# A change to a kernel

A Trainium2 kernel in raw Bass. Each change is traced through the code before it is run; then its result is given, and at the end why.

## The inputs

From the reference program:

~~~python
D_MODEL = 1024
BATCH = 1
SEQ = 256
DEPTH = 2
N_META = 16
D_ATTN = 512
D_REC = 512
D_MIX = D_ATTN + D_REC
ATTN_HEADS = 4
ATTN_HEAD_DIM = 64
V_HEAD_DIM = 2 * ATTN_HEAD_DIM
ROPE_DIM = ATTN_HEAD_DIM // 4
ROPE_THETA = 500000.0
REC_BLOCKS = 8
REC_BLOCK_DIM = D_REC // REC_BLOCKS
CONV_WIDTH = 4
LRU_C = 8.0
D_FF = -(-8 * D_MODEL // (3 * 256)) * 256
Q_BLOCK = 128
EPS = 1e-6
N_IN = 3 * D_ATTN + 2 * D_REC
GRID_W = 64
CTX_LEN = 256
NEG_INF = -1e30
MIX_WIDTH = D_MODEL
A_GROUPS = 4
A_CHUNK = 128
A_WIDTH = MIX_WIDTH // 2
A_GDIM = A_WIDTH // A_GROUPS
B_HEADS = 8
B_WIDTH = MIX_WIDTH - A_WIDTH
B_HDIM = B_WIDTH // B_HEADS
NA_ROWS = 8
NA_COLS = 16
NA_QCB = NA_COLS
NA_KCB = 2 * NA_COLS
C_HEADS = 16
C_KV_HEADS = 4
C_HDIM = D_MODEL // C_HEADS
C_QBLOCK = 128
ROPE_THETA_2 = 10000.0
D_FF_2 = 2816
CONV_W = 3
N_EVEN = (DEPTH + 1) // 2
N_ODD = DEPTH // 2
IN_AB = 2 * A_WIDTH + 3 * B_WIDTH
IN_C = (C_HEADS + 2 * C_KV_HEADS) * C_HDIM
_drawn_inputs = setup_inputs
def setup_inputs(seed=0):
    out = dict(first_inputs(seed))
    for name, value in second_inputs(seed + 1).items():
        if name != "x":
            out[name + "_2"] = value
    return out
def setup_inputs(seed=0):
    import zlib
    import numpy as np
    out = dict(_drawn_inputs(seed))
    spreads = {}
    factors = {'q_norm_g': 5.636,
     'k_norm_g': 4.985,
     'lambda_q2': 4.035,
     'subln_g': 3.866,
     'b_rg': 8.0,
     'b_ig': 8.0,
     'rec_norm_g': 3.589,
     'norm_ffn_g': 3.559,
     'a_b_s_2': 46.448,
     'a_v_g_2': 64.0,
     'b_rpb_2': 64.0,
     'c_q_g_2': 64.0,
     'c_k_g_2': 64.0,
     'conv_b_2': 52.867,
     'ctx_2': 3.201,
     'c_ctx_2': 3.305,
     'b_ada_2': 8.0,
     'norm_g_2': 6.278}
    for name, (base, spread) in spreads.items():
        noise = np.random.default_rng([zlib.crc32(name.encode()), seed]).standard_normal(out[name].shape)
        drawn = base * np.exp(spread * noise) if base else spread * noise
        out[name] = __import__('jax').numpy.asarray(drawn.astype(out[name].dtype))
    for name, factor in factors.items():
        out[name] = (out[name] * factor).astype(out[name].dtype)
    return out
~~~

## The kernel

This version passes the check below. Parts that the changes do not touch are left out, as marked.

~~~python
import math
from contextlib import ExitStack
import numpy as np
import concourse.bass as bass
from concourse import mybir
F32 = mybir.dt.float32
F32R = mybir.dt.float32r
ACT = mybir.ActivationFunctionType
ALU = mybir.AluOpType
AX_X = mybir.AxisListType.X
P = 128
D = 1024
KD = D // P
META = 16
SEQ = 256
# ... lines 16 to 98 left out
def program(nc, hT, ctxT, params, lamv, wgate, wsb, rpb, c_both, c_first, c_second,
            w_in1, w_out1, w_gu1, w_dn1, w_ada, w_in2, w_out2, w_qkv, w_outc, w_up2, w_dn2, out):
    ctx = ExitStack()
    with ctx:
# ... lines 103 to 105 left out
        def S(name):
            if name not in sems:
                sems[name] = ctx.enter_context(nc.semaphore(name))
            return sems[name]
# ... lines 110 to 123 left out
        tmp = sb("tmp", 5120)
# ... lines 125 to 136 left out
        XH, XL = tiles(XH_t, 0, KD, 512), tiles(XL_t, 0, KD, 512)
        XHf = tiles(XH_t.bitcast(F32), 0, KD, 512)
# ... lines 139 to 159 left out
        def modc(l, vec, what, k):
            c = ((l * 2 + vec) * 5 + what) * 8 + k
# ... lines 162 to 172 left out
        class Linear:
            def __init__(self, kind, src, n, T, rhs, ready, dst=None, tile0=0, kt=KD, ada=0, layer=0, x0=0, held=0, parts=None,
# ... lines 175 to 177 left out
                self.x0 = x0
                self.parts, self.lead, self.tail = parts, lead, None
                self.ahead = 4 if lead and len(parts) < len(lead.halves) else 0
# ... lines 181 to 252 left out
        XV = (XH, XL)
# ... lines 254 to 265 left out
        plan = []
        class AdaSlots:
            def __init__(self, n):
# ... lines 269 to 271 left out
                plan.append(("ada", self))
# ... lines 273 to 275 left out
        class Norm:
            def __init__(self, kind, l, T, src, groups, alone=False, own=0):
# ... lines 278 to 287 left out
                self.xr0 = take("x_ready", KD * G if kind == "pre" else 0)
# ... lines 289 to 296 left out
            def value(self, name, k, v=0):
                return {"n_sq": self.q0 + k + 1, "n_acc": self.a0 + k,
                        "n_xn": self.xn[v] + k + 1 if v < len(self.xn) else 0, "n_hi": self.h0 + v * KD + k + 1,
                        "x_ready": self.xr0 + v * KD + k + 1, "post": self.p0 + v * KD // 2 + k + 1}[name]
        class Joint:
            def __init__(self, l, what, l_next, front, chunk, writer):
                self.writer, writer.tail = writer, self
                T = self.T = writer.T
                self.halves = [(v, SEQ * v, (l, v, what), (l_next, v, front), (chunk, v)) for v in range(T // SEQ)]
                V = len(self.halves)
                self.n = take("joint", 1)
# ... lines 308 to 311 left out
                self.f0 = take("j_hn", 4 * V)
                self.xr0 = take("x_ready", 4 * V)
                self.x0 = take("j_x", 8 * V)
                self.host, self.at, self.after = None, {}, {}
                plan.append(("joint", self))
# ... lines 317 to 326 left out
            def high(self, v, p):
                return "j_x", self.x0 + 8 * v + 2 * p + 1
            def ready(self, v):
                return lambda k: ("x_ready", self.xr0 + 4 * v + k // 2 + 1)
        def ffn(l, T, kind, w_up, w_dn, dst, ready, held=0, ada=0, mods=None, parts=None, lead=None):
            for hf in range(2):
# ... lines 333 to 335 left out
                plan.append(("linear", up))
                if hf == 0:
                    first_up = up
                    plan.append(("turn", l))
                elif mods:
                    plan.append(("mods", mods))
# ... lines 342 to 344 left out
                plan.append(("linear", dn))
            return first_up, dn
        def tiles_ready(n, v=None):
            v = len(n.groups) - 1 if v is None else v
            return lambda k: ("x_ready", n.value("x_ready", k, v))
        def all_ready():
            v = total["x_ready"]
            return lambda k: ("x_ready", v)
        def norm(writers, *a):
# ... lines 354 to 358 left out
            plan.append(("norm", n))
            return n
        writers = []
        for l in range(2):
            n = norm(writers, "pre", l, T1, H1, [(0, T1, ("mixg", l), None)])
            rdy = tiles_ready(n)
            for tile0, n in ((0, 2), (4, 2), (8, 6)):
# ... lines 366 to 370 left out
                plan.append(("linear", a))
            plan.append(("mix1", l))
            x0 = take("x_ready", 5)
            T, HV, skip = ((T1, H1, 0), (SEQ, H2, META))[l]
            first = linear("add", w_out1[l], 2, T, XV, lambda k, x0=x0: ("x_ready", x0 + (k + 2 if k < 4 else 1)), dst=HV,
                           x0=skip)
            first.early, first.order = [4, 5, 6, 7], [0, 1, 2, 3]
            plan.append(("linear", first))
            held = AdaSlots(8)
            rest = linear("add", w_out1[l], 2, T, XV, all_ready(), dst=HV, tile0=4, x0=skip)
            plan.append(("linear", rest))
# ... lines 382 to 386 left out
        for l in range(2):
            both = [(0, SEQ, (l, 0, A_MIX), (0, 0)), (SEQ, T2, (l, 1, A_MIX), (0, 1))]
            T = T2 if l == 0 else SEQ
            if l == 0:
# ... lines 391 to 396 left out
                plan.append(("linear", w))
                for tile0, n, step in ((16, 2, 0), (8, 4, 4)):
                    rest = linear("copy", w_in2, n, T2, XV, rdy, dst=prj2, tile0=tile0)
                    rest.beside = ("gmlp", step)
                    plan.append(("linear", rest))
                plan.append(("mix2", 0))
                mixed = lambda k: ("g_ready", k + 1) if k < 4 else ("a_low", 2 * (k - 3))
            else:
# ... lines 405 to 411 left out
                plan += [("linear", q), ("linear", q2), ("linear", kv)]
                plan.append(("mix3", 0))
                plan.append(("mods", (1, 2, 5)))
                mixed = lambda k: ("a_low", 8 + k + 1)
            w = linear("copy", w_out2 if l == 0 else w_outc, 4, T, XV, mixed, dst=YV)
            plan.append(("linear", w))
            w.after = ("a_low", 8)
            j = Joint(l, G_MIX, l, A_FFN, 24, w)
            up, last = ffn(l, T, "conv", w_up2, w_dn2, YV, None, held=(6, 4)[l], ada=(5, 0)[l],
                           mods=(1, 5, 6) if l else (1, 0, 2), lead=j,
                           parts=[(a, a + SEQ, j.ready(v)) for v, a, *_ in j.halves])
# ... lines 423 to 428 left out
        plan.append(("update", (last_post, 0, None)))
# ... lines 430 to 443 left out
        j_m, j_hn, j_xf = ([tiles(tmp, c + 512 * j, 2, SEQ) for j in range(2)] for c in (3584, 1536, 2560))
# ... lines 445 to 447 left out
        def joint_rows(b, V):
            return PB[:, 3 if b else 0, 64 * V * b:64 * V * (b + 1)]
# ... lines 450 to 516 left out
        def value_bank(rows=slice(0, P)):
# ... lines 518 to 556 left out
        def _(sp):
# ... lines 558 to 564 left out
            def ada_load(slot, r):
                b, q = divmod(slot, 4)
# ... lines 567 to 581 left out
            for idx, (what, L) in enumerate(plan):
                if what == "ada":
                    for n in range(L.n):
                        ada_load(L.first + n, L.raw0 + n)
                if what == "linear":
                    if L.lru and L.lru[1] == 4:
                        if L.lru[0]:
                            sp.wait_ge(S("n_sum"), plan[idx - 3][1].index + 1)
# ... lines 590 to 607 left out
        def _(pe):
# ... lines 609 to 618 left out
            def ada_sums(slot, r):
                b, q = divmod(slot, 4)
# ... lines 621 to 636 left out
            def out_early(L, o):
                s, oo = divmod(o, 2)
                pe.wait_ge(raw_done[L.chunk(s, oo)[0] % RAW], L.split(0, s, oo))
                w = L.place(s, oo)
                for k in L.early:
                    c = w + k * P
                    for m, (W, X) in enumerate(((WH_t, XH), (WH_t, XL), (WL_t, XH))):
                        pe.matmul(PA[:, (L.b0 + o) % 4, 0:L.T], W[:, c:c + P], X[:, k, L.x0:L.x0 + L.T],
                                  start=(k == L.early[0] and m == 0), stop=False)
            def linear_pe(L):
# ... lines 647 to 652 left out
                def body(i, s):
# ... lines 654 to 657 left out
                    for oo in range(L.outs):
# ... lines 659 to 674 left out
                        for n, k in enumerate(L.order):
# ... lines 676 to 679 left out
                            for m, (W, X) in enumerate(((WH_t, hi), (WH_t, lo), (WL_t, hi))):
                                mm = pe.matmul(PA[:, (L.b0 + o) % 4, 0:T], W[:, c:c + P], X[:, k, L.x0:L.x0 + T],
# ... lines 682 to 759 left out
            def joint_pe(J):
                V = len(J.halves)
                def add(x, b, nb, start, stop):
                    for j in range(4):
                        mm = pe.matmul(PB[32 * j:32 * j + 32, 3 if b else 0, 64 * V * b:64 * V * (b + nb)].rearrange(
                            "p (s h t) -> p s h t", s=nb, h=V), ones[:, 0:32],
# ... lines 766 to 777 left out
                for r in range(2):
                    keep_busy(PA[:, 0, :], (1, 3)[r])
                    pe.wait_ge(S("j_rc"), 3 * J.n + 2 * r + 1)
                    for j in range(4):
                        one = ident[:, 32 * j:32 * j + 1].to_broadcast([P, P])
                        mm = pe.matmul(quarter(PB[:, (0, 3)[r], 0:J.T], j), one,
                                       j_r[r][:, 0:64 * V].rearrange("p (h t) -> p h t", h=V), start=True, stop=True)
                    mm.then_inc(S("j_sum"), 1)
                norm_slots_pe(J, "end")
            def norm_pe(n):
# ... lines 788 to 813 left out
                for j in range(4):
                    r = slice(32 * j, 32 * j + 32)
# ... lines 816 to 822 left out
            def lru_gates(l, half):
# ... lines 824 to 832 left out
                for i in (2 * half, 2 * half + 1):
                    for g in range(2):
                        w = slice((g * 4 + i) * P, (g * 4 + i + 1) * P)
# ... lines 836 to 847 left out
            def spread_quarters(g):
                for i in range(4):
                    for j in range(4):
                        for c in range(2):
                            r, x = slice(32 * j, 32 * j + 32), 32 * j + 8 * i + 4 * c
# ... lines 853 to 890 left out
            def mix1_pe(l):
# ... lines 892 to 914 left out
                def scores(u):
                    if u >= 2:
                        pe.wait_ge(S("at_m"), 9 * l + u - 1)
                    for c in range(2):
                        r = slice(64 * c, 64 * c + 64)
                        ps = PA[:, 2 * (u % 2) + c, :]
                        if u:
                            h, qb = divmod(u - 1, 2)
# ... lines 923 to 983 left out
                pe.wait_ge(S("x_ready"), out.ready(4)[1])
# ... lines 985 to 1000 left out
            def attend_pe(second, n, scores, keys, value, beside):
# ... lines 1002 to 1011 left out
                def values(v):
# ... lines 1013 to 1016 left out
                    for j, kb in enumerate(blocks):
                        for c in range(2):
                            mm = pe.matmul(value_bank(slice(64 * c, 64 * c + 64)), value(v, c, kb),
# ... lines 1020 to 1064 left out
            def mix2_pe(before):
# ... lines 1066 to 1071 left out
                def scores(p):
                    i, b = divmod(p, 4)
# ... lines 1074 to 1076 left out
                    for c in range(2):
                        r = slice(64 * c, 64 * c + 64)
# ... lines 1079 to 1099 left out
            def spread_heads(n):
                pe.wait_ge(S("m3_rows"), turn_of[n] + 1)
                for j in range(4):
                    r = slice(32 * j, 32 * j + 32)
# ... lines 1104 to 1147 left out
            def mix3_pe(before):
# ... lines 1149 to 1155 left out
                def scores(p):
                    j, b = divmod(p, 2)
# ... lines 1158 to 1161 left out
                    for c in range(2):
                        r = slice(64 * c, 64 * c + 64)
# ... lines 1164 to 1172 left out
            for what, x in plan:
                if what == "linear":
                    linear_pe(x)
                    before = x
                elif what == "norm":
                    norm_pe(x)
                elif what == "joint":
                    joint_pe(x)
                elif what in ("turn", "mods"):
                    ada_turn()
                elif what == "mix1":
                    mix1_pe(x)
                elif what == "mix2":
                    mix2_pe(before)
                elif what == "mix3":
                    mix3_pe(before)
        @block.vector
        def _(dve):
# ... lines 1191 to 1195 left out
            def split_lo(L, i, s, q):
# ... lines 1197 to 1199 left out
                dve.tensor_tensor(WL_t[:, w:w + L.cols], RAWV[:, r % RAW, part * UNIT:part * UNIT + L.cols],
                                  WHf[:, w:w + L.cols], ALU.subtract).then_inc(raw_done[r % RAW], L.units)
# ... lines 1202 to 1225 left out
            def linear_dve(L):
                T, st = L.T, L.step
                def hidden_low(i, s, prod):
                    dve.wait_ge(S("hid_hi"), L.h0 + s + 1 + i * st)
                    k = s + i * st
                    dve.tensor_tensor(AL[:, k, 0:T], prod, AHf[:, k, 0:T], ALU.subtract).then_inc(S("hid"), 1)
# ... lines 1232 to 1322 left out
                        if not final:
                            splits(1)
                        hidden_low(i, s, a)
                        if final:
                            splits(0)
                            splits(1)
                    if L.lru:
                        lru_dve(L.lru[0], L.lru[1] + s)
                m = max(L.n - L.lag, 0)
                repeat(dve, m, L.step, body, L.loop)
                for s in range(m, L.n):
                    body(0, s)
            def norm_dve(n):
                T = n.T
                if n.alone:
                    for k in range(1, KD):
                        accumulate(n, k)
                dve.wait_ge(S("n_rt"), n.r0 + 1)
                dve.reciprocal(root[:, 0:T // 4], root[:, 0:T // 4]).then_inc(S("n_rc"), 1)
                if deferred:
                    split_lo(*deferred.pop(0))
                if n.index == 0:
                    dve.wait_ge(S("gain_loaded"), 16)
                dve.wait_ge(S("n_cp"), n.r0 + 1)
                if n.kind == "post":
                    return
                def scale(v, k):
                    a, b, gain, _ = n.groups[v]
                    if k >= 4:
                        dve.wait_ge(S("x_ready"), n.value("x_ready", k - 4, v))
                    g = pcol(gain, k) if isinstance(gain[0], str) else modc(*gain, k)
                    dve.scalar_tensor_tensor(scaled(a, b, k), n.src[:, k, a:b], g, rt[:, a:b], ALU.mult,
                                             ALU.mult).then_inc(S("n_xn"), 1)
                def low(v, k):
                    a, b, _, shift = n.groups[v]
                    dve.wait_ge(S("n_hi"), n.value("n_hi", k, v))
                    if shift is None:
                        ins = dve.tensor_tensor(XL[:, k, a:b], scaled(a, b, k), XHf[:, k, a:b], ALU.subtract)
                    else:
                        ins = dve.scalar_tensor_tensor(XL[:, k, a:b], scaled(a, b, k), shiftc(n.l, shift, k),
                                                       XHf[:, k, a:b], ALU.add, ALU.subtract)
                    ins.then_inc(S("x_ready"), 1)
                for v in range(len(n.groups)):
                    for k in range(KD + 2):
                        if k < KD:
                            scale(v, k)
                        if k == 1:
                            low(v, 0)
                        elif k >= 3:
                            low(v, k - 2)
                        if n.index == 0 and k in (3, 7, 8, 9):
                            split_lo(lins[0], 0, *head[max(k - 6, 0)])
                    while deferred:
                        split_lo(*deferred.pop(0))
            def joint_dve(J):
                V = len(J.halves)
                g0, w = 2 * J.n, 64 * V
                updated = {}
                r, r2, t = (x[:, 0:w] for x in j_r)
                dve.wait_ge(S("j_rt"), g0 + 1)
                dve.reciprocal(r, r).then_inc(S("j_rc"), 1)
                def product(g):
                    v, p = divmod(g, 4)
                    link(dve.tensor_tensor(j_m[g % 2], YV[:, 2 * p:2 * p + 2, SEQ * v:SEQ * v + SEQ], joint_root(0, v),
                                           ALU.mult))
                def update(g):
                    v, p = divmod(g, 4)
                    h = H2[:, 2 * p:2 * p + 2, SEQ * v:SEQ * v + SEQ]
                    count[0] += 1
                    updated[g] = count[0]
                    dve.tensor_tensor(h, h, j_m[g % 2], ALU.add).then_inc(S("dve_chain"), 1)
                def normed(g):
                    v, p = divmod(g, 4)
# ... lines 1396 to 1406 stand in the diff
                link(dve.scalar_tensor_tensor(t, joint_rows(1, V), 2.0, t, ALU.mult, ALU.add))
                link(dve.tensor_tensor(t, t, r, ALU.mult))
                link(dve.tensor_tensor(t, t, arow[:, 0:w], ALU.add))
                dve.tensor_scalar(arow[:, 0:w], t, 0.0, None, ALU.max).then_inc(S("j_rc"), 1)
                dve.wait_ge(S("j_sum"), 4 * J.n + 3)
                product(0)
                dve.wait_ge(S("j_rt"), g0 + 2)
                dve.reciprocal(r2, r2).then_inc(S("j_rc"), 1)
                update(0)
                dve.wait_ge(S("j_sum"), 4 * J.n + 4)
# ... lines 1417 to 1424 stand in the diff
                    if g > 4 and ahead:
                        split_lo(*ahead.pop(0))
                    if g + 1 < 4 * V:
                        product(g + 1)
# ... lines 1429 to 1435 stand in the diff
            def update_dve(n, v):
                a, b, gain, _ = n.groups[v]
                for p in range(KD // 2 + 1):
                    if p < KD // 2:
                        if p >= 2:
                            dve.wait_ge(S("post"), n.value("post", p - 2, v))
                        for k in (2 * p, 2 * p + 1):
                            dve.scalar_tensor_tensor(scaled(a, b, k), n.src[:, k, a:b], modc(*gain, k), rt[:, a:b],
                                                     ALU.mult, ALU.mult).then_inc(S("n_xn"), 1)
                    if p:
                        k = 2 * p - 2
                        dve.wait_ge(S("n_xn"), n.value("n_xn", k + 1, v))
                        x = a // SEQ * 4 + k % 4
                        dve.tensor_tensor(H2[:, k:k + 2, a:b], H2[:, k:k + 2, a:b], xnq[:, x:x + 2, :],
                                          ALU.add).then_inc(S("post"), 1)
            def columns_dve():
                dve.wait_ge(S("par_loaded"), 32)
                for j in range(4):
                    a = 4608 + j * 128
                    last = dve.tensor_tensor_reduce(tmp[:, 4416:4480], tmp[:, a:a + 64], tmp[:, a + 64:a + 128], 1.0, 0.0,
                                                    ALU.mult, ALU.add, lsum[:, j:j + 1])
                    link(last)
                dve.tensor_scalar(cqg8, pcol("cqg"), 0.125, None, ALU.mult).then_inc(S("lam_dot"), 1)
                for l in range(2):
                    li = 0.8 - 0.6 * math.exp(-0.3 * l)
                    dve.tensor_scalar(gsub[:, l:l + 1], pcol(("subg", l)), 1.0 - li, None, ALU.mult)
                dve.wait_ge(S("lam_exp"), 1)
                for l in range(2):
                    li = 0.8 - 0.6 * math.exp(-0.3 * l)
                    dve.scalar_tensor_tensor(nlam[:, l:l + 1], lsum[:, 2 * l + 1:2 * l + 2], -li,
                                             lsum[:, 2 * l:2 * l + 1], ALU.add, ALU.subtract)
                dve.wait_ge(S("lru_exp"), 1)
                e, z, z2, p = (sc[:, 8 * j:8 * j + 8] for j in range(4))
                link(dve.tensor_scalar(z, e, 2.0, None, ALU.add))
                link(dve.reciprocal(z, z))
                link(dve.tensor_tensor(z, z, e, ALU.mult))
                link(dve.tensor_tensor(z2, z, z, ALU.mult))
                link(dve.tensor_scalar(p, z2, 1.0 / 17, None, ALU.mult))
                for c in (15, 13, 11, 9, 7, 5, 3):
                    link(dve.scalar_tensor_tensor(p, p, 1.0 / c, z2, ALU.add, ALU.mult))
                link(dve.scalar_tensor_tensor(p, p, 1.0, z, ALU.add, ALU.mult))
                link(dve.tensor_scalar(z2, pcol("lru", 0, 8), 0.0, 8.0, ALU.min, ALU.mult))
                link(dve.scalar_tensor_tensor(nls, p, -16.0, z2, ALU.mult, ALU.add))
                dve.tensor_scalar(pls, nls, -1.0, None, ALU.mult).then_inc(S("nls_ready"), 1)
            dve.memset(small[:, 0:1], EPS).then_inc(S("eps_ready"), 1)
            dve.memset(cpad_t[:, :], 0.0).then_inc(S("eps_ready"), 1)
            def mods_dve(l, c0, c1):
                dve.wait_ge(S("ada_free"), 6 * l + c1)
                for v in range(2):
                    link(dve.tensor_tensor(av(l, v, 8 * c0, 8 * (c1 - c0)), av(l, v, 8 * c0, 8 * (c1 - c0)),
                                           pcol(("bada", l), 8 * c0, 8 * (c1 - c0)), ALU.add))
                for v in range(2):
                    def m(what):
                        c = ((l * 2 + v) * 5 + what) * 8
                        return mod[:, c:c + 8]
                    def g(j):
                        return pcol(("ng", l), 8 * j, 8)
                    if c0 <= 1 < c1:
                        last = dve.scalar_tensor_tensor(m(A_MIX), av(l, v, 8, 8), 1.0, g(0), ALU.add, ALU.mult)
                    if c0 <= 2 < c1:
                        last = dve.tensor_tensor(m(G_MIX), av(l, v, 16, 8), g(1), ALU.mult)
                    if c0 <= 4 < c1:
                        last = dve.scalar_tensor_tensor(m(A_FFN), av(l, v, 32, 8), 1.0, g(2), ALU.add, ALU.mult)
                    if c0 <= 5 < c1:
                        last = dve.tensor_tensor(m(G_FFN), av(l, v, 40, 8), g(3), ALU.mult)
                link(last)
                dve.tensor_copy(sc[:, 32:33], sc[:, 0:1]).then_inc(S("mods"), 1)
                if l and c0 == 0:
                    for g, gain in enumerate((cqg8, pcol("ckg"))):
                        last = dve.tensor_scalar(rotg2[g], rot2, gain, None, ALU.mult)
                    last.then_inc(S("rotg2"), 1)
            def lru_dve(l, stage):
                if stage == 0:
                    dve.wait_ge(S("wg_hi"), l + 1)
                    dve.tensor_tensor(wgl_t, wg_raw, wgh_f, ALU.subtract).then_inc(S("wg_lo"), 1)
# ... lines 1511 to 1519 left out
                elif stage == 2:
                    dve.wait_ge(S("lr_xh"), l + 1)
                    dve.tensor_tensor(XCL, XC, XCHf, ALU.subtract).then_inc(S("lr_xs"), 1)
# ... lines 1523 to 1542 left out
                elif stage == 12:
                    dve.wait_ge(S("lr_hi"), l + 1)
                    dve.tensor_tensor(XL[:, 4:8, 0:T1], IG, XHf[:, 4:8, 0:T1], ALU.subtract).then_inc(S("x_ready"), 1)
# ... lines 1546 to 1578 left out
            def mix1_dve(l):
# ... lines 1580 to 1630 left out
                def o_low(h):
                    dve.wait_ge(S("o_hi"), 4 * l + h + 1)
                    dve.tensor_tensor(XL[:, h, 0:T1], OB[:, h, :], XHf[:, h, 0:T1], ALU.subtract).then_inc(S("x_ready"), 1)
# ... lines 1634 to 1640 left out
            def gmlp_dve(L, o):
                VA, UU = prj2[:, 4:8, :], prj2[:, 0:4, :]
                if o == 1:
                    dve.wait_ge(S("g_sum"), 1)
                    link(dve.tensor_scalar(g_mu, PB[:, 2, :], 1.0 / 512, None, ALU.mult))
                    for i in range(4):
                        dve.tensor_tensor(VA[:, i, :], VA[:, i, :], g_mu, ALU.subtract).then_inc(S("g_vc"), 1)
# ... lines 1648 to 1669 left out
            def mix2_dve():
                def gmlp_low(t):
                    if 2 <= t < 6:
                        g = t - 2
                        dve.wait_ge(S("g_hi"), g + 1)
                        dve.tensor_tensor(XL[:, g, :], prj2[:, 4 + g, :], XHf[:, g, :],
                                          ALU.subtract).then_inc(S("g_ready"), 1)
                attend("a2", 0, 16, lambda p: 512 if p % 4 < 2 else 256, lambda v: (v // 2 + 4, v % 2 * 256), gmlp_low)
            def attend(name, P0, n, width, place, beside):
# ... lines 1679 to 1692 left out
                def lowv(v):
                    k, col = place(v)
                    dve.wait_ge(S("a_hi"), P0 // 2 + v + 1)
                    dve.tensor_tensor(XL[:, k, col:col + 256], value_bank(),
                                      XHf[:, k, col:col + 256], ALU.subtract).then_inc(S("a_low"), 1)
# ... lines 1698 to 1723 left out
            def head_low(n):
                dve.wait_ge(S("m3_rh"), turn_of[n] + 1)
                dve.tensor_tensor(m3_RL[n], m3_row[n], m3_RHf[n], ALU.subtract).then_inc(S("m3_rows"), 1)
# ... lines 1727 to 1764 left out
            for what, x in plan:
                if what == "linear":
                    linear_dve(x)
                elif what == "norm":
# ... lines 1769 to 1771 left out
                elif what == "mix1":
                    mix1_dve(x)
                elif what == "mods":
                    mods_dve(*x)
                elif what == "joint":
                    joint_dve(x)
                elif what == "update":
                    update_dve(*x[:2])
                elif what == "mix2":
                    mix2_dve()
                elif what == "mix3":
                    mix3_dve()
        @block.scalar
        def _(act):
# ... lines 1786 to 1804 left out
            def ada_sums(slot, r):
                b, q = divmod(slot, 4)
# ... lines 1807 to 1824 left out
            def tail_gain(J, k, ps):
# ... lines 1826 to 1834 left out
                for v, a, gain, _, _ in J.halves:
# ... lines 1836 to 1889 left out
                                    {"gmlp": gmlp_act, "heads": heads_act, "first": first_act}[L.beside[0]](
                                        L, L.beside[1] + o)
                                    continue
                            elif L.stat:
                                k = (0 if L.kt == FH else L.tile0) + L.outs * s + q
                                ahead = L.kt == FH and k < KD - 1
                                if ahead:
                                    splits(q)
                                act.wait_ge(S("of_dve"), L.d0 + L.outs * s + q + 1)
                                if L.stat.T > T and k == 0:
                                    act.wait_ge(S("ctx_loaded"), 16)
                                square(L.stat, k, L.dst[:, k, 0:L.stat.T])
                                if k == KD - 1:
                                    deferred.extend(todo[q])
                                elif not ahead:
                                    splits(q)
                                continue
                            splits(q)
                    elif L.kind == "glu":
                        done(0)
                        if not first(i, s, 2) or L.tile0:
                            act.wait_ge(S("of_dve"), L.d0 + s - 1 + i * st)
                        act.activation(glu_g[s % 2][:, 0:T], PA[:, (L.b0 + 2 * s) % 4, 0:T], ACT.Silu).then_inc(S("of_act"), 1)
                        splits(0)
                        done(1)
                        splits(1)
                    elif L.kind == "conv":
                        if not first(i, s, 2) or L.tile0:
                            act.wait_ge(S("hid"), L.h0 + s - 1 + i * st)
                        four = L.parts and isinstance(i, int) and s < 2
                        for x in range(2):
                            o = 2 * s + x
                            done(x)
                            c = 2 * L.tile0 + o + i * (2 * st)
                            act.activation(conv[s % 2][x][:, 0:T], PA[:, (L.b0 + o) % 4, 0:T], ACT.Identity,
                                           bias=biasv(L.layer)[:, bass.ds(c, 1)],
                                           scale=tapv(L.layer, 1)[:, bass.ds(c, 1)]).then_inc(S("conv_mid"), 1)
                            if four and x == 0:
                                splits(0)
                        if not four:
                            splits(0)
                        if s == L.n - 1:
                            splits(1)
                        act.wait_ge(S("of_dve"), L.d0 + 2 * s + 2 + i * (2 * st))
                        g = conv[s % 2][1][:, 0:T]
                        act.activation(g, g, ACT.Silu).then_inc(S("conv_silu"), 1)
                        if s < L.n - 1:
                            splits(1)
                        act.wait_ge(S("conv_prod"), L.c0 + s + 1 + i * st)
                        hidden_high(i, s, conv[s % 2][0][:, 0:T])
                    if L.lru:
                        lru_act(L.lru[0], L.lru[1] + s, L)
                    if L.kind == "glu":
                        act.wait_ge(S("of_dve"), L.d0 + s + 1 + i * st)
                        hidden_high(i, s, glu_p[s % 2][:, 0:T])
                m = max(L.n - L.lag, 0)
                repeat(act, m, L.step, body, L.loop)
                for s in range(m, L.n):
                    body(0, s)
            def joint_act(J):
                V = len(J.halves)
                w = 64 * V
                act.wait_ge(S("j_sum"), 4 * J.n + 1)
                act.activation(j_r[0][:, 0:w], joint_rows(0, V), ACT.Sqrt, bias=eps, scale=1.0 / D).then_inc(S("j_rt"), 1)
                if deferred:
                    split_hi(*deferred.pop(0))
                act.wait_ge(S("j_rc"), 3 * J.n + 2)
                act.activation(j_r[1][:, 0:w], arow[:, 0:w], ACT.Sqrt, bias=eps, scale=1.0 / D).then_inc(S("j_rt"), 1)
                while deferred:
                    split_hi(*deferred.pop(0))
                ahead = J.host.ahead
# ... lines 1961 to 1966 stand in the diff
                                                 bias=shiftc(gain[0], shift, k), scale=modc(*gain, k))
                        ins.then_inc(S("j_x"), 1)
                        for k in (2 * p, 2 * p + 1):
                            ins = act.activation(j_xf[p % 2][:, k % 2, :], x[:, k % 2, :], ACT.Identity,
                                                 bias=shiftc(gain[0], shift, k), scale=modc(*gain, k))
                        ins.then_inc(S("j_x"), 1)
                        if v and ahead:
                            L = J.host
                            act.wait_ge(S("out_ready"), L.tile(0, p // 2, p % 2))
                            act.activation(L.dst[:, L.tile0 + p, 0:L.T], PA[:, (L.b0 + p) % 4, 0:L.T],
                                           ACT.Copy).then_inc(S("of_act"), 1)
                            for y in L.split_early(p):
                                split_hi(*y)
                        for slot, r in J.after.get(4 * v + p, []):
                            ada_sums(slot, r)
            def norm_act(n, idx):
                T = n.T
                if n.alone:
                    root_table()
                    for k in range(KD):
                        if idx == 0:
                            act.wait_ge(S(f"hT_loaded{k // 2}"), 16)
                        square(n, k, n.src[:, k, 0:T])
                if idx == 0:
                    act.wait_ge(S("spread_loaded"), 16)
                    act.activation(spread[:, :], tmp[:, 4480:4608], ACT.Copy).then_inc(S("spread_ready"), 1)
                act.wait_ge(S("n_sum"), n.index + 1)
                act.activation(root[:, 0:T // 4], PB[:, 0, 0:T // 4], ACT.Sqrt, bias=eps, scale=1.0 / D).then_inc(S("n_rt"), 1)
                if deferred:
                    split_hi(*deferred.pop(0))
                if idx == 0:
                    split_hi(lins[0], 0, *head[0])
                act.wait_ge(S("n_bc"), n.r0 + 1)
                o, x = rt[:, 0:T].rearrange("p (j t) -> p j t", j=4), spread_roots(n)
                if T == T2:
                    o, x = rt[:, 0:T].rearrange("p (h j t) -> p j h t", h=2, j=4), x.rearrange("p j (h t) -> p j h t", h=2)
                act.activation(o, x, ACT.Copy).then_inc(S("n_cp"), 1)
                if n is second_start:
                    act.activation(arow, PB[:, 0, 0:T // 4], ACT.Copy)
                while deferred:
                    split_hi(*deferred.pop(0))
                if n.kind == "post":
                    return
                for v, (a, b, _, shift) in enumerate(n.groups):
                    for k in range(KD):
                        act.wait_ge(S("n_xn"), n.value("n_xn", k, v))
                        if shift is None:
                            ins = act.activation(XH[:, k, a:b], scaled(a, b, k), ACT.Copy)
                        else:
                            ins = act.activation(XH[:, k, a:b], scaled(a, b, k), ACT.Identity,
                                                 bias=shiftc(n.l, shift, k))
                        ins.then_inc(S("n_hi"), 1)
                        if idx == 0 and k < 3:
                            split_hi(lins[0], 0, *head[k + 1])
                for slot, r in n.slots:
                    ada_sums(slot, r)
            act.wait_ge(S("eps_ready"), 1)
            def columns_act():
                act.wait_ge(S("par_loaded"), 32)
                act.wait_ge(S("eps_ready"), 2)
                act.activation(cpad[:, :, 0:2], pcol("cvec", 0, 16).rearrange("p (k v) -> p k v", v=2),
                               ACT.Silu).then_inc(S("cvec_ready"), 1)
                act.wait_ge(S("lam_dot"), 1)
                act.activation(lsum, lsum, ACT.Exp).then_inc(S("lam_exp"), 1)
                link(act.activation(sc[:, 0:8], pcol("lru", 0, 8), ACT.Abs))
                act.activation(sc[:, 0:8], sc[:, 0:8], ACT.Exp, scale=-1.0).then_inc(S("lru_exp"), 1)
            def lru_act(l, stage, L):
                if stage == 0:
                    act.wait_ge(S("wg_loaded"), 16 * (l + 1))
                    act.activation(wgh_t, wg_raw, ACT.Copy).then_inc(S("wg_hi"), 1)
                elif stage == 1:
# ... lines 2038 to 2217 left out
                    act.activation(prj2[:, 8:12, :], prj2[:, 8:12, :], ACT.Copy, scale=0.125).then_inc(S("q2_ready"), 1)
            def mix2_act():
                def gmlp_high(t):
                    if t < 4:
                        act.wait_ge(S("g_y"), t + 1)
                        act.activation(XH[:, t, :], prj2[:, 4 + t, :], ACT.Copy).then_inc(S("g_hi"), 1)
                attend_act("a2", 0, 16, lambda v: (v // 2 + 4, v % 2 * 256), lambda p: 4 if p % 4 < 2 else 2, gmlp_high)
            def head_squares(n):
                act.activation(m3_SQ[n], M3[n][0], ACT.Square).then_inc(S("m3_sq"), 1)
            def head_roots(n):
                act.wait_ge(S("m3_sum"), turn_of[n] + 1)
                act.activation(m3_row[n], m3_sums[n], ACT.Sqrt, bias=eps, scale=1.0 / 64).then_inc(S("m3_rt"), 1)
            def head_high(n):
                act.wait_ge(S("m3_rc"), turn_of[n] + 1)
                act.activation(m3_RH[n], m3_row[n], ACT.Copy).then_inc(S("m3_rh"), 1)
            def heads_act(L, o):
                if o == 0:
                    ada_columns()
                elif o == 1:
                    act.wait_ge(S("of_act"), L.a0)
                    act.wait_ge(S(L.scaled[0]), L.scaled[1])
                    head_squares(1)
                elif o == 2:
                    head_roots(1)
                elif o == 3:
                    head_high(1)
                    act.wait_ge(S("of_act"), L.a0 + 4)
                    head_squares(2)
                elif o == 4:
                    head_roots(2)
                elif o == 5:
                    head_high(2)
                    act.wait_ge(S("of_act"), L.a0 + 2)
                    head_squares(0)
                elif o == 6:
                    head_roots(0)
            def mix3_act():
                for n in range(2):
                    act.wait_ge(S("v3_T"), n + 1)
                    act.activation(m3_V[:, 2 * n:2 * n + 2, :], PB[:, 2 + n, :].rearrange("p (n c) -> p n c", c=256),
                                   ACT.Copy).then_inc(S("v3_ev"), 1)
                attend_act("a3", 16, 16, lambda v: (v, 0), lambda p: 4, lambda t: None)
            before = None
            for idx, (what, x) in enumerate(plan):
                if what == "linear":
                    linear_act(x)
                    before = x
                elif what == "norm":
                    norm_act(x, idx)
                    if idx == 0:
                        columns_act()
                elif what in ("turn", "mods"):
                    ada_columns()
                elif what == "joint":
                    joint_act(x)
                elif what == "mix1":
                    mix1_act(x)
                elif what == "mix2":
                    mix2_act()
                elif what == "mix3":
                    mix3_act()
        @block.gpsimd
        def _(pool):
            pool.wait_ge(S("mods"), 1)
            pool.wait_ge(S("n_cp"), second_start.r0 + 1)
            ns = c_second.shape[1]
            pool.dma_start(cphase[:, 0:ns], c_second).then_inc(S("csecond_loaded"), 16)
            pool.dma_start(cphase[:, ns:ns + 1024], wsb).then_inc(S("csecond_loaded"), 16)
            for r in range(4):
                for h in range(8):
                    q2, half = r // 2, r % 2
# ... lines 2289 to 2294 stand in the diff
    return np.ascontiguousarray(t.transpose(2, 1, 3, 0, 4)).reshape(n // group, P, group * kt * P)
def pairs(w):
    return w.reshape(w.shape[0], 2, FT, P).transpose(0, 2, 1, 3).reshape(w.shape[0], 2 * FF)
def down(w):
    return np.concatenate([tiles_of(w, 0, FH, 1), tiles_of(w, FH, FH, 1)], 0)
def columns(v):
    return v.reshape(-1, P).T
def kernel(**inputs):
    import concourse.bacc as bacc
    from concourse.bass_utils import run_bass_kernel_spmd
    i = {k: np.asarray(v) for k, v in inputs.items()}
    par = np.zeros((P, NPARAM), np.float32)
    def put(name, a):
        c, w = PARAM[name]
        assert a.shape == (P, w), (name, a.shape, w)
        par[:, c:c + w] = a
    for l in range(2):
        put(("mixg", l), columns(i["norm_mix_g"][l]))
        put(("ffng", l), columns(i["norm_ffn_g"][l]))
        put(("qg", l), np.tile(i["q_norm_g"][l], 2)[:, None])
        put(("kg", l), np.tile(i["k_norm_g"][l], 2)[:, None])
        put(("subg", l), i["subln_g"][l][:, None])
        put(("cw", l), columns(i["conv_w"][l].reshape(-1)))
        put(("cb", l), columns(i["conv_b"][l]))
        put(("brg", l), columns(i["b_rg"][l]))
        put(("big", l), columns(i["b_ig"][l]))
        put(("recg", l), columns(i["rec_norm_g"][l]))
        put(("ng", l), columns(i["norm_g_2"][l].reshape(-1)))
        put(("bada", l), columns(i["b_ada_2"][l]))
        put(("fcw", l), columns(pairs(i["conv_w_2"][l]).reshape(-1)))
        put(("fcb", l), columns(pairs(i["conv_b_2"][l][None]).reshape(-1)))
    put("lru", columns(i["lru_L"].reshape(-1)))
    put("avg", columns(i["a_v_g_2"][0]))
    put("cqg", np.tile(i["c_q_g_2"][0], 2)[:, None])
    put("ckg", np.tile(i["c_k_g_2"][0], 2)[:, None])
    put("cvec", np.stack([i["c_2"][0], i["c_ctx_2"]], 1).reshape(KD, P, 2).transpose(1, 0, 2).reshape(P, 16))
    lam = np.stack([i["lambda_q1"], i["lambda_k1"], i["lambda_q2"], i["lambda_k2"]], 1).reshape(1, LAM_COLS)
    wg = np.zeros((2, 2, 64, 2, 4, 2, 64), np.float32)
    for b in range(2):
        for g, name in enumerate(("w_rg", "w_ig")):
            wg[:, b, :, g, :, b, :] = i[name].reshape(2, 4, 2, 64, 64)[:, :, b].transpose(0, 2, 1, 3)
    w_in = np.concatenate([i["w_in"][:, :, 1536:], i["w_in"][:, :, :1536]], 2)
    order = [h for j in range(8) for h in ((j, 4 + j) if j < 4 else (4 + j, 8 + j))]
    wq = i["w_qkv_c_2"][0]
    wq = np.concatenate([wq[:, :1024].reshape(D, 16, 64)[:, order].reshape(D, 1024), wq[:, 1024:]], 1)
    wo = i["w_out_c_2"][0].reshape(16, 64, D)[order].reshape(D, D)
    both, first_c, second_c = constant_columns()
    arrays = {
        "hT": np.concatenate([i["meta_tokens"], i["x"][0]], 0).T,
        "ctxT": i["ctx_2"][0].T,
        "params": par,
        "lamv": np.broadcast_to(lam, (P, LAM_COLS)),
        "wgate": wg.reshape(2, P, 1024),
        "wsb": np.concatenate([i["a_w_s_2"][0].transpose(2, 0, 1).reshape(P, 512),
                               np.broadcast_to(i["a_b_s_2"][0].reshape(1, 512), (P, 512))], 1),
        "rpb": i["b_rpb_2"][0],
        "c_both": both, "c_first": first_c, "c_second": second_c,
        "w_in1": np.stack([tiles_of(w_in[l], 0, KD, 2) for l in range(2)]),
        "w_out1": np.stack([tiles_of(i["w_out"][l], 0, KD, 2) for l in range(2)]),
        "w_gu1": np.stack([tiles_of(pairs(i["w_gu"][l]), 0, KD, 2) for l in range(2)]),
        "w_dn1": np.stack([down(i["w_down"][l]) for l in range(2)]),
        "w_ada": i["w_ada_2"].reshape(2, 2, 4, P, 24, 256).transpose(0, 4, 1, 3, 2, 5).reshape(96, P, 1024),
        "w_in2": tiles_of(i["w_in_ab_2"][0], 0, KD, 2),
        "w_out2": tiles_of(i["w_out_ab_2"][0], 0, KD, 2),
        "w_qkv": tiles_of(wq, 0, KD, 2),
        "w_outc": tiles_of(wo, 0, KD, 2),
        "w_up2": np.stack([tiles_of(pairs(i["w_up_2"][l]), 0, KD, 2) for l in range(2)]),
        "w_dn2": np.stack([down(i["w_down_2"][l]) for l in range(2)]),
    }
    nc = bacc.Bacc("TRN2", target_bir_lowering=False, num_devices=1)
    fed, args = {}, {}
# ... lines 2366 to 2373 left out
~~~

## The check

Each version is built for the chip and then run in the instruction-level simulator with its race detector on. The run must end, and the outputs must be finite and agree with the reference within bounds. A version can fail by a data race, a semaphore race, a deadlock, NaN or inf, wrong values, a read of memory that it has not written, or a refusal by the build. The simulator fills memory that was never written with NaN and refuses most reads of bytes that still belong to an earlier tile. The race detector takes semaphore waits and drains, with what follows from them, as order. Queue order serves between TensorE's matmuls and transposes, except in the row-tile case below; on another engine it does not order a compute instruction's write after an earlier compute instruction's read, whatever the distance. It also counts as data races, when nothing orders them, two engines on one PSUM bank and 32-partition quadrant, reads included; two matmuls from different row tiles of one tiling mode into one bank and quadrant; and two Pool instructions in which different Q7 cores both read or both write the same 16 partitions, the cores being counted from each operand's start partition. A wait on an engine's compute instruction covers its earlier compute instructions. Most reads of SBUF or PSUM bytes last written under another tensor's name are refused, padding included.

## Change 1, to the kernel above

~~~diff
--- before.py
+++ after.py
@@ -1396,11 +1396,6 @@
                     dve.wait_ge(S("dve_chain"), updated[g])
                     dve.tensor_tensor(j_hn[g % 2], H2[:, 2 * p:2 * p + 2, SEQ * v:SEQ * v + SEQ], joint_root(1, v),
                                       ALU.mult).then_inc(S("j_hn"), 1)
-                def low(g):
-                    v, p = divmod(g, 4)
-                    dve.wait_ge(S("j_x"), J.x0 + 2 * g + 2)
-                    k, c = slice(2 * p, 2 * p + 2), slice(SEQ * v, SEQ * v + SEQ)
-                    dve.tensor_tensor(XL[:, k, c], j_xf[g % 2], XHf[:, k, c], ALU.subtract).then_inc(S("x_ready"), 1)
                 dve.wait_ge(S("j_rc"), 3 * J.n + 1)
                 dve.wait_ge(S("j_sum"), 4 * J.n + 2)
                 link(dve.tensor_tensor(t, joint_rows(2, V), r, ALU.mult))
@@ -1417,8 +1412,6 @@
                 ahead = [x for o in range(J.host.ahead) for x in J.host.split_early(o)]
                 for g in range(4 * V):
                     normed(g)
-                    if g:
-                        low(g - 1)
                     if g == (2 if ahead else 4):
                         while deferred:
                             split_lo(*deferred.pop(0))
@@ -1429,7 +1422,6 @@
                         update(g + 1)
                 if ahead:
                     split_lo(*ahead.pop(0))
-                low(4 * V - 1)
                 for x in deferred + ahead:
                     split_lo(*x)
                 deferred.clear()
@@ -1961,6 +1953,8 @@
                 for v, a, _, gain, shift in J.halves:
                     for p in range(4):
                         act.wait_ge(S("j_hn"), J.f0 + 4 * v + p + 1)
+                        if 4 * v + p >= 2:
+                            act.wait_ge(S("x_ready"), J.xr0 + 4 * v + p - 1)
                         x = j_hn[p % 2]
                         for k in (2 * p, 2 * p + 1):
                             ins = act.activation(XH[:, k, a:a + SEQ], x[:, k % 2, :], ACT.Identity,
@@ -2289,6 +2283,15 @@
                     src = bass.AP(rpb.tensor, h * 465 + (7 - r) * 31 + 15 - 63, [[1, 64], [31, 4], [1, 64]])
                     dst = Y[half * 64:half * 64 + 64, (h * 2 + q2) * 256:(h * 2 + q2 + 1) * 256]
                     pool.dma_start(dst.rearrange("p (a b) -> p a b", a=4), src).then_inc(S("rpb_loaded"), 16)
+            def joint_pool(J):
+                for g in range(4 * len(J.halves)):
+                    v, p = divmod(g, 4)
+                    pool.wait_ge(S("j_x"), J.x0 + 2 * g + 2)
+                    k, c = slice(2 * p, 2 * p + 2), slice(SEQ * v, SEQ * v + SEQ)
+                    pool.tensor_tensor(XL[:, k, c], j_xf[g % 2], XHf[:, k, c], ALU.subtract).then_inc(S("x_ready"), 1)
+            for what, x in plan:
+                if what == "joint":
+                    joint_pool(x)
 def tiles_of(w, k0, kt, group):
     n = w.shape[1] // P
     t = w[k0 * P:(k0 + kt) * P].reshape(kt, P, n // group, group, P)
~~~

### Trace

1. The hunks, in order.
- Hunk 1 (1396): deletes the vector engine's `low(g)`, which waits on `j_x`, reads `j_xf[g % 2]` and `XHf`, writes `XL`, and increments `x_ready`.
- Hunk 2 (1417): deletes the call `low(g - 1)` from the loop over `g`.
- Hunk 3 (1429): deletes the last call, `low(4 * V - 1)`.
- Hunk 4 (1961): `joint_act` gains a wait on `x_ready` at `J.xr0 + 4 * v + p - 1` from the third pair on.
- Hunk 5 (2289): GpSimd gains `joint_pool`, with the same wait on `j_x`, the same subtraction and the same increment, run for every joint of the plan after the existing DMAs.

2. Is the new instruction legal on GpSimd? Its operands are `XL`, `j_xf` and `XHf`. `j_xf` is cut from `tmp`, which comes from `sb("tmp", 5120)`, and `XH`/`XL` are the operands that the matmuls take as moving data, so they are in SBUF. The Trainium skill, on the GPSIMD engine, forbids PSUM operands and lists a two-input elementwise operation as slower but legal. All operands start at partition 0, so each core reads and writes its own 16 partitions. Closed.

3. Are the bytes that GpSimd reads written first? For pair g, ACT writes `XH` for two tiles and increments `j_x`, then writes `j_xf[p % 2]` for two tiles and increments `j_x`. That makes two increments per g. GpSimd waits for `J.x0 + 2 * g + 2`: 2 at g = 0, 4 at g = 1, and 8V at g = 4V − 1, above x0. `take("j_x", 8 * V)` reserves exactly that range. The wait covers ACT's earlier instructions. Closed.

4. Does the new ACT wait protect `j_xf`? At g = 2, ACT overwrites `j_xf[0]`, which GpSimd reads for g = 0 and then releases by raising `x_ready` to xr0 + 1. The wait is `J.xr0 + 2 - 1`, that is xr0 + 1. At g = 3 the value is xr0 + 2. At g = 4 (v = 1, p = 0) it is xr0 + 3, which is the release of g = 2. The last trip with V = 2, g = 7, waits for xr0 + 6, the release of g = 5. The counts fit. Closed for `j_xf`.

5. Can `x_ready` be met by different increments? Inside the joint only GpSimd now raises it. Increments made earlier by the vector engine precede `j_hn` on that queue, and GpSimd's first increment follows `j_hn` through ACT's `j_x`. The earlier increments are therefore ordered first. Whatever the vector engine raises after a joint depends on the left-out lines of the plan, but no printed line raises it during a joint. No semaphore fault is shown.

6. Can the new waits form a cycle? GpSimd first waits for `mods` and `n_cp`, both raised before the first joint's data is needed according to the printed plan order. Then GpSimd g = 0 needs ACT g = 0, and ACT g = 2 needs GpSimd g = 0. No arrow points backwards. Closed.

7. Is `XL` free when GpSimd writes it? The chain is PE sums, `j_sum`, vector engine, `j_hn`, ACT, `j_x`, GpSimd. PE matmuls complete in program order, and the earlier readers of `XL` are matmuls ahead of those sums. Closed.

8. What else did the removed block's wait order? The deleted `low(g)` began with `dve.wait_ge(S("j_x"), J.x0 + 2 * g + 2)`. That made the vector engine wait for ACT, which is the reader of `j_hn`. The question is whether `normed` still waits for ACT before it reuses a buffer of `j_hn`.

`normed(g)` writes `j_hn[g % 2]` with only `dve.wait_ge(S("dve_chain"), updated[g])` in front. ACT reads that buffer as `x = j_hn[p % 2]` in four activations. The buffers number two: `j_hn` is built for `j in range(2)`, each 512 columns wide at 1536 and 2048.

9. The old order, run by hand. At g = 0 the engine does `normed(0)`, `product(1)`, `update(1)`. At g = 1 it does `normed(1)`, then `low(0)`, which waits for `j_x` at x0 + 2, so ACT has finished all its reads of `j_hn[0]`. At g = 2, `normed(2)` writes `j_hn[0]` after that wait. The old code was ordered by the deleted wait.

10. The new order, run by hand.
- g = 0: `normed(0)` writes `j_hn[0]` and raises `j_hn` to f0 + 1; then come `product(1)` and `update(1)`.
- g = 1: the wait on `updated[1]`; `normed(1)` writes `j_hn[1]`; then `product(2)` and `update(2)`.
- g = 2: the wait on `updated[2]`; `normed(2)` writes `j_hn[0]`.

ACT starts on `j_hn[0]` after f0 + 1 and reads it in two activations into `XH` and two into `j_xf[0]`. No wait of the vector engine from `normed(0)` to `normed(2)` names `j_x` or any other semaphore that ACT raises after those reads.

11. Is there another path from ACT to the vector engine before `normed(2)`? The candidates are these.
- `dve_chain` is raised by this engine's `update`, and `link` wraps its `product`; the definition of `link` is left out, but its use here is on vector instructions only.
- `split_lo` may wait for ACT's high half, but the deferred calls run `if g == (2 if ahead else 4)`, after `normed(2)`, and the `ahead` calls need `g > 4`.
- The waits on `j_rt` and `j_sum` all come before the loop.
- `product` and `update` touch `YV`, `j_m`, `H2` and `joint_root`, none released by ACT in this loop.

All of the loop's lines are printed, so nothing closes the gap. The write of `j_hn[0]` at g = 2 is unordered with ACT's reads for g = 0.

12. Does hunk 4 help here? It holds ACT back at g = 2 until GpSimd is done with g = 0, but gives the vector engine no order. It makes ACT slower, while the vector engine may run on through the following pairs. The same hole is open at every g from 2 on for want of the per-pair wait, and `normed(3)` does the same to `j_hn[1]`.

13. Is `j_m` still safe? `product(g + 1)` overwrites what `update(g - 1)` read, and `normed(g - 1)` waited for that update's `dve_chain` value. Closed.

14. Forecast. Moving the subtraction is legal, its counts fit, and `j_xf` is guarded anew. The deleted `j_x` wait also guarded `j_hn`, and no line replaces it. The first joint already has `normed(2)` writing SBUF bytes that ACT may still be reading, with no semaphore between them. The detector does not depend on timing for this, so a data race on `j_hn` should be reported. Wrong values, if ACT lags far enough, would only be a consequence of the same hole.

Verdict before the run: it fails with a data race (chance of passing: 3 in 100).

### Result

The version failed with a data race.

~~~text
RaceCondition: Single-core race (core 0)
WRITE(tmp) without proper synchronization with prior op READ(tmp) which is Activation instruction #754, but this WRITE is only synchronized with Activation instructions through #751.
Prior Instruction I-17458 : ACT Activation out=[dt.float32@tmp_set+2560:[[5120, 128], [1, 256]]] in=[dt.float32@tmp_set+1536:[[5120, 128], [1, 256]], dt.float32@ada_set+48:[[192, 128], [2, 1]], dt.float32@mod_set+16:[[160, 128], [1, 1]], 0] func=ActivationFunctionType.Identity 
Current Instruction I-14478 : DVE TensorTensor wait:S[dve_chain]>=110 out=[dt.float32@tmp_set+1536:[[5120, 128], [1, 512]]] in=[dt.float32@H_t_set+2128:[[4224, 128], [528, 2], [1, 256]], dt.float32@PB_set+1536:[[2048, 128], [0, 2], [1, 256]]] op=AluOpType.mult  update:S[j_hn]++1
~~~

## Trying a fix

Steps 8 to 11 found it: DVE I-14478 writes `tmp` from column 1536, `j_hn[0]`, under `dve_chain` >= 110 only, ordered through ACT #751 and not after the read by ACT #754. `normed` must wait for `j_x` at pair g - 2's second increment, covering all four reads.

~~~diff
--- before.py
+++ after.py
@@ -1395,4 +1395,6 @@
                     v, p = divmod(g, 4)
                     dve.wait_ge(S("dve_chain"), updated[g])
+                    if g >= 2:
+                        dve.wait_ge(S("j_x"), J.x0 + 2 * g - 2)
                     dve.tensor_tensor(j_hn[g % 2], H2[:, 2 * p:2 * p + 2, SEQ * v:SEQ * v + SEQ], joint_root(1, v),
                                       ALU.mult).then_inc(S("j_hn"), 1)
~~~

At g = 2 the wait is x0 + 2, at g = 3 x0 + 4: each is the end of the reads of the same buffer. ACT's pair g - 2 needs no later pair, so no cycle arises. The remaining risk is after the joint: a consumer of only the first half could let another engine reuse `j_xf` or other `tmp` columns before GpSimd finishes, and those lines are left out. A pass is likely. Chance of passing: 80 in 100.

The patched version passed the check.

The pass confirms that the wait closes the race on `j_hn`, with no second fault shown; the patched version was not run on a chip. It cures the fault and gives up no part of the change, only the vector engine's freedom to run more than two pairs ahead of ACT. The same wait before the call `normed(g)` would serve. The forecast's risk after the joint rests on left-out lines, as it says; none showed. Hunk 4 was not tested alone.

## Why change 1 failed

The rule that decides the case is the check's: a write needs semaphore order after an earlier read on another engine. The Trainium skill's architecture overview likewise calls unsynchronised access to the same memory by independent engines a real hazard. Before the change, from g = 1 on, the `j_x` wait in `low(g - 1)` stood between `normed(g)` and `normed(g + 1)`, which reuses the buffer of pair g - 1.

On a chip a lagging ACT could read the third pair's data; not run.

The trace in hindsight. Steps 8 to 11 decided it, and the message and the passing run bear them out.

Step 12's "The same hole is open at every g from 2 on" goes further than the print: from g = 2 or 4 on, `split_lo` calls follow whose waits are left out. Steps 5 and 7 rest partly on left-out lines, and so does step 6 for the plan order.

The patched version keeps GpSimd's subtraction and ACT's `x_ready` wait. In the simulator this settles the doubts over operand legality, `j_xf`, the `x_ready` counts, a cycle and `XL`.

To carry over. When a consumer moves to another engine, list every buffer that its deleted wait released on the old engine, not only those the moved instruction touches; here the wait for `j_xf` also freed the two `j_hn` buffers.
